# A change to a kernel

A Trainium2 kernel in Tile. Each change is traced through the code before it is run; then its result is given, and at the end why.

## The inputs

From the reference program:

~~~python
D_MODEL = 1024
BATCH = 1
SEQ = 2048
DEPTH = 1
DEC_BATCH = 8
DEC_SEQ = 4
PAST_LEN = 16384
PAGE_SIZE = 128
D_MIX = D_MODEL
GLA_HEADS = 4
GLA_DV = (D_MIX // 2) // GLA_HEADS
GLA_DK = GLA_DV // 2
GLA_KW = GLA_HEADS * GLA_DK
GLA_VW = GLA_HEADS * GLA_DV
GLA_GATE_RANK = 16
GLA_GATE_TAU = 16.0
SSD_INNER = D_MIX - GLA_VW
SSD_HEAD_DIM = 64
SSD_HEADS = SSD_INNER // SSD_HEAD_DIM
SSD_GROUPS = 2
SSD_STATE = 128
SSD_CONV = 4
SSD_CONV_CH = SSD_INNER + 2 * SSD_GROUPS * SSD_STATE
CHUNK = 64
MEM_LEN = 256
XA_HEADS = 4
XA_HEAD_DIM = D_MODEL // XA_HEADS
D_FF = -(-8 * D_MODEL // (3 * 256)) * 256
IN_SIZES = (GLA_KW, GLA_KW, GLA_VW, GLA_VW, GLA_GATE_RANK, SSD_INNER, SSD_CONV_CH, SSD_HEADS)
IN_COLS = sum(IN_SIZES)
EPS = 1e-6
kernel_name = 'hymba_gla_ssd_xmem_step'
~~~

The reference program's inputs, by name, type and shape:

~~~text
x_prompt: float32 [1, 2048, 1024]
x_sample: float32 [8, 4, 1024]
mem_prompt: float32 [1, 256, 1024]
state_gla: float32 [1, 8, 4, 64, 128]
state_ssm: float32 [1, 8, 8, 64, 128]
state_conv: float32 [1, 8, 3, 1024]
cache_mem_k: float32 [1, 8, 256, 4, 256]
cache_mem_v: float32 [1, 8, 256, 4, 256]
ln_mix_pre: float32 [1, 1024]
ln_mix_post: float32 [1, 1024]
w_in: float32 [1, 1024, 3096]
gla_gate_w2: float32 [1, 16, 256]
gla_gate_b: float32 [1, 256]
gla_norm_w: float32 [1, 128]
ssd_conv_w: float32 [1, 4, 1024]
ssd_conv_b: float32 [1, 1024]
ssd_dt_bias: float32 [1, 8]
ssd_A_log: float32 [1, 8]
ssd_D: float32 [1, 8]
ssd_norm_w: float32 [1, 512]
w_out: float32 [1, 1024, 1024]
ln_xa_pre: float32 [1, 1024]
ln_xa_post: float32 [1, 1024]
mem_norm_w: float32 [1, 1024]
w_xq: float32 [1, 1024, 1024]
w_xk: float32 [1, 1024, 1024]
w_xv: float32 [1, 1024, 1024]
w_xo: float32 [1, 1024, 1024]
ln_ffn_pre: float32 [1, 1024]
ln_ffn_post: float32 [1, 1024]
w_gate: float32 [1, 1024, 2816]
w_up: float32 [1, 1024, 2816]
w_down: float32 [1, 2816, 1024]
~~~

## The kernel

This version passes the check below. Parts that the changes do not touch are left out, as marked.

~~~python
from collections import deque
from contextlib import ExitStack
import numpy as np
import concourse.bass as bass
import concourse.tile as tile
from concourse import mybir
from concourse._compat import with_exitstack
from concourse.masks import make_identity
F32 = mybir.dt.float32
F32R = mybir.dt.float32r
I32 = mybir.dt.int32
AF = mybir.ActivationFunctionType
# ... lines 13 to 15 left out
P = 128
D = 1024
# ... lines 18 to 22 left out
FF = 2816
FT = FF // P
EPS = 1e-6
MEM = 256
AHEAD = 40
COLS = dict(gmix=KT, gxa=KT, gff=KT, gmem=KT, gate_b=2, glaw=1, convw=32, convb=8, dtb=8, alog=8, Dh=8, D=4, ssd_w=4)
def f(ap):
    return ap.bitcast(F32)
@with_exitstack
def hymba_kernel(ctx: ExitStack, tc: tile.TileContext, a: dict, o: dict, dbg: dict | None = None):
# ... lines 33 to 37 left out
    const = ctx.enter_context(tc.tile_pool(name="const", bufs=1))
    sctx = ctx.enter_context(ExitStack())
    samp = sctx.enter_context(tc.tile_pool(name="samp", bufs=1, side="right"))
    small = ctx.enter_context(tc.tile_pool(name="small", bufs=4))
    wctx = ctx.enter_context(ExitStack())
    wp = wctx.enter_context(tc.tile_pool(name="wp", bufs=2))
# ... lines 44 to 46 left out
    def mxt():
        return mx.tile([P, 512], F32, name="mx")
# ... lines 49 to 51 left out
    def step(q):
        while q:
            try:
                next(q[0])
                return
            except StopIteration:
                q.popleft()
# ... lines 59 to 61 left out
    NJ = seq // 256
# ... lines 63 to 85 left out
    last = [None]
    def wload(src, pieces=1, pool=None, raws=None):
        raw = (raws or wp).tile([P, 1024], F32, name="wraw", bufs=2)
        nc.sync.dma_start(out=raw, in_=src)
        hi, lo = ((pool or wp).tile([P, 1024], F32R, name=n, bufs=1 if pool else 3) for n in ("whi", "wlo"))
        w = 1024 // pieces
        with tc.high_priority(offset=AHEAD):
# ... lines 93 to 97 left out
    def three(ps, wh, wl, ah, al, start, stop, more=False):
        nc.tensor.matmul(ps, lhsT=wh, rhs=ah, start=start, stop=False, skip_group_check=more)
        nc.tensor.matmul(ps, lhsT=wh, rhs=al, start=False, stop=False, skip_group_check=more)
        nc.tensor.matmul(ps, lhsT=wl, rhs=ah, start=False, stop=stop, skip_group_check=more)
    def rstd_of(ss, n, width, rows=P, cols=1):
        ms = small.tile([P, 8], F32, name="ms")
        nc.vector.tensor_scalar(ms[:rows, :cols], ss, 1.0 / width, EPS, op0=ALU.mult, op1=ALU.add)
        rs = small.tile([P, 8], F32, name=n)
# ... lines 106 to 132 left out
        for j, ps in enumerate(pss):
# ... lines 134 to 148 left out
    def right_pool(name):
        return actx.enter_context(tc.tile_pool(name=name, bufs=1, side="right", reuse_waits="tile"))
# ... lines 151 to 159 left out
    def tokens(b):
# ... lines 161 to 167 left out
            sss = small.tile([P, 8], F32, name="ss")
# ... lines 169 to 177 left out
        ss = small.tile([P, 8], F32, name="ss")
# ... lines 179 to 192 left out
        rs = rstd_of(ss[:, 0:4], "rs", D, cols=4)
        if has_s:
            nc.vector.tensor_copy(rcol[:, 0:4], rs[:, 0:4])
        ps = mxt()
# ... lines 197 to 224 left out
        for kt in range(KT):
# ... lines 226 to 245 left out
    for _ in tokens(0):
# ... lines 247 to 253 left out
    ahead = const.tile([P, 8], F32, name="ahead")
# ... lines 255 to 274 left out
    wqk = tc.dram_tile([2, 4, P, 2, 512], F32, name="wqk")
    wvo = tc.dram_tile([2, 4, P, 2, 512], F32, name="wvo")
    kv = tc.dram_tile([2, 8, P, MEM], F32, name="kv")
    def memory():
      with ExitStack() as mctx:
        pm = mctx.enter_context(tc.tile_pool(name="pm", bufs=1, side="right"))
# ... lines 281 to 285 left out
        def load(q):
            r = mt_([P, 2, MEM], "memr", bufs=2)
            nc.scalar.dma_start(out=r, in_=a["memT"][q * 2 * P:(q + 1) * 2 * P].rearrange("(k p) m -> p k m", p=P))
            raws.append(r)
# ... lines 290 to 300 left out
        ss = mt_([P, 2], "mss")
# ... lines 302 to 311 left out
        rs = rstd_of(ss[:, 0:2], "rs", D, cols=2)
        ps = mxt()
# ... lines 314 to 320 left out
        for which, weights in enumerate((a["w_xk"], a["w_xv"])):
            for u in range(8):
                _, wh, wl = wload(weights[u], 2, pm if u % 2 else None, raws=pm)
# ... lines 324 to 333 left out
    wX = tc.dram_tile([3, 4, P, 4, 512], F32, name="wX")
# ... lines 335 to 351 left out
    def folds(which):
        pa2 = late["pa2"]
        def fold_qk(n, h, Kh, Kl):
            pss = [acct() for _ in range(2)]
            _, wh, wl = wload(a["w_xqT"][n, h])
# ... lines 357 to 368 left out
        def fold_vo(n, h, Vh, Vl):
            pss = [acct() for _ in range(2)]
            _, wh, wl = wload(a["w_xo"][n, h])
# ... lines 372 to 380 left out
        for h in range(4):
# ... lines 382 to 385 left out
            hi, lo = (pa2.tile([P, 2, MEM], F32R, name=n) for n in ("fh", "fl"))
# ... lines 387 to 392 left out
    def block(b):
# ... lines 394 to 403 left out
        def pieces(pss):
            if has_s:
                return [(pss[0][:, 0:272], 0, 272, False), (pss[1][:, 0:240], 272, 512, False), (pss[1][:, 240:272], 0, 32, True)]
            return [(pss[0], 0, 512, False)]
        def fm(u):
            _, wh, wl = w_first.pop() if w_first else wload(a["w_in_fm"][u])
# ... lines 410 to 418 left out
        def fm_narrow(u):
            raw = wp.tile([P, 1024], F32, name="wraw", bufs=2)
            nc.sync.dma_start(out=raw, in_=a["w_in_fm"][u])
            both = wp.tile([P, 1024], F32R, name="whi", bufs=3)
# ... lines 423 to 455 left out
        for pp, lo, hi, of_s in fm_narrow(12):
# ... lines 457 to 527 left out
        def tm(n):
            ps = [acct() for i in range(4)]
            psv = mxt() if has_s else None
            for u in range(4):
# ... lines 532 to 539 left out
                if has_s:
                    for kk in range(2):
                        kt = 2 * u + kk
                        g0 = (kt % 4) * 32
# ... lines 544 to 566 left out
        if has_s:
            side.append(s_turn(s_z, psv, pa.tile([P, 512], F32, name="xdt")[:NS]))
# ... lines 569 to 594 left out
        def ssd_first(c):
# ... lines 596 to 600 left out
            px = mxt()
# ... lines 602 to 632 left out
        def ssd_second(c, M, xdt, xw, xD, Bt):
# ... lines 634 to 651 left out
            ss = small.tile([P, 8], F32, name="ss")
            for g in range(2):
                junk = pa.tile([P, 256], F32, name="junk")
                nc.scalar.activation(junk, y[:, g * 256:(g + 1) * 256], AF.Square, accum_out=ss[:, g:g + 1])
            rs = rstd_of(ss[:, 0:2], "rs", 256, cols=2)
            for g in range(2):
                nc.vector.tensor_scalar(y[:, g * 256:(g + 1) * 256], y[:, g * 256:(g + 1) * 256], rs[:, g:g + 1], None, op0=ALU.mult)
            return y
        def chunks(first, second, tile0):
# ... lines 661 to 663 left out
            for c in range(NCH):
                if y is not None:
# ... lines 666 to 673 left out
        side.append(chunks(ssd_first, ssd_second, 4))
        step(side)
# ... lines 676 to 682 left out
        if b + 1 < NB:
            nxt.append(tokens(b + 1))
        q = pa2.tile([P, 2, BT], F32, name="q")
        k = pa2.tile([P, 2, BT], F32, name="k")
        for j in range(2):
            for pp, lo, hi, of_s in fm(8 + j):
                if of_s:
                    keep(s_q[:, j], pp, lo, hi, of_s)
                    continue
                nc.vector.scalar_tensor_tensor(q[:, j, lo:hi], pp, 0.125, dd[j][0][:, lo:hi], op0=ALU.mult, op1=ALU.mult)
# ... lines 693 to 695 left out
        for j in range(2):
            for pp, lo, hi, of_s in fm(10 + j):
                if of_s:
                    keep(s_k[:, j], pp, lo, hi, of_s)
                    continue
                nc.vector.tensor_tensor(k[:, j, lo:hi], pp, dd[j][1][:, lo:hi], op=ALU.mult)
# ... lines 702 to 717 left out
        def gla_first(c):
            cs = slice(c * CH, (c + 1) * CH)
# ... lines 720 to 734 left out
        def gla_second(c, am, kt_):
            cs = slice(c * CH, (c + 1) * CH)
# ... lines 737 to 753 left out
            for j in range(2):
                nc.vector.tensor_scalar(Sg[:, j], Sg[:, j], ebl[:, j, c:c + 1], None, op0=ALU.mult)
                nc.vector.scalar_tensor_tensor(Sg[:, j], pS[:, j * P:(j + 1) * P], el[:, j, c:c + 1], Sg[:, j], op0=ALU.mult, op1=ALU.add)
            ss = small.tile([P, 8], F32, name="ss")
            of = lambda h: po[h % 2][:, (h // 2) * P:(h // 2 + 1) * P]
            for h in range(4):
                nc.scalar.activation(v[c][:, h * P:(h + 1) * P], of(h), AF.Square, accum_out=ss[:, h:h + 1])
            rs = rstd_of(ss[:, 0:4], "rs", 128, cols=4)
            for h in range(4):
                y = gt[:, c, h * P:(h + 1) * P]
                nc.vector.scalar_tensor_tensor(y, of(h), rs[:, h:h + 1], y, op0=ALU.mult, op1=ALU.mult)
            return gt[:, c]
        side.append(chunks(gla_first, gla_second, 0))
        step(side)
    back.append(memory())
    step(back)
# ... lines 770 to 773 left out
    while side or last_folds:
        step(last_folds)
        step(side)
        step(last_folds)
# ... lines 778 to 782 left out
    hX = tc.dram_tile([seq, D], F32, name="hX")
    hXs = tc.dram_tile([NS, D], F32, name="hXs")
    sm2 = {}
    def sample_mixer():
      mixS, rsel, rmk = (sm2[n] for n in ("mixS", "rsel", "rmk"))
      with ExitStack() as mctx:
        pm = mctx.enter_context(tc.tile_pool(name="sm", bufs=1, side="right", reuse_waits="tile"))
# ... lines 790 to 797 left out
        blk = mt_([NS, NS], "blk")
        nc.vector.tensor_copy(blk.rearrange("p (r t) -> p r t", t=4), rsel.unsqueeze(2).broadcast_to([NS, NR, 4]))
        bm = mt_([NS, NS], "bm")
        nc.vector.tensor_tensor(bm, blk, triu[:NS, :NS], op=ALU.mult)
# ... lines 802 to 809 left out
        def stacked(shape, name, src, at, lo):
            t = mt_(shape, name, F32R)
            for g in at:
                nc.scalar.activation(t[32 * g:32 * g + 32], src, AF.Copy)
            nc.vector.tensor_tensor(t[32 * lo:32 * lo + 32], src, f(t)[0:32], op=ALU.subtract)
# ... lines 815 to 834 left out
        for i in range(8):
            c4 = cvs[:, i].rearrange("p (r t) -> p r t", t=4)
            nc.vector.tensor_scalar(c4, s_xbc[:, i, :, 0:4], convw[:, i, 0:1], convb[:, i:i + 1], op0=ALU.mult, op1=ALU.add)
            for j in range(1, 4):
                nc.vector.scalar_tensor_tensor(c4, s_xbc[:, i, :, j:j + 4], convw[:, i, j:j + 1], c4, op0=ALU.mult, op1=ALU.add)
        sxc = cvs
        silu(s_z, s_g, sxc)
        def sample_ssd():
# ... lines 843 to 847 left out
            nc.vector.tensor_tensor(dA, dt, ahead[:NS], op=ALU.mult)
# ... lines 849 to 853 left out
            nc.tensor.matmul(ps[0:NS, 8:16], lhsT=blk, rhs=dA, start=True, stop=True)
# ... lines 855 to 858 left out
            nc.vector.tensor_tensor(wd, ll, lc, op=ALU.subtract)
# ... lines 860 to 881 left out
            nc.vector.tensor_tensor(M, ps[0:NS, 0:256].rearrange("p (h t) -> p h t", t=NS), lc.unsqueeze(2).broadcast_to([NS, 8, NS]), op=ALU.subtract)
# ... lines 883 to 922 left out
            nc.vector.tensor_tensor(y, pyi[0:64, 0:256], y, op=ALU.add)
# ... lines 924 to 928 left out
            for g in range(2):
                for j in range(2):
                    nc.vector.scalar_tensor_tensor(yF[:, g, j], sxc[:, 2 * g + j], Dw[:, 2 * g + j:2 * g + j + 1], ps[:, j * 64 + g * NS:j * 64 + (g + 1) * NS], op0=ALU.mult, op1=ALU.add)
# ... lines 932 to 945 left out
            for r in range(NR):
# ... lines 947 to 954 left out
                nc.vector.tensor_tensor(so, so, ps, op=ALU.add)
                nc.gpsimd.dma_start(out=o["ssm_s"][r], in_=so)
                yield
        def sample_gla():
            b = mt_([P, 2, NS], "gb")
            pss = []
            for j in range(2):
                ps = mxt()
                nc.tensor.matmul(ps[:, 0:NS], lhsT=w2[:, j * P:(j + 1) * P], rhs=s_sp[0:16], start=True, stop=True)
                pss.append(ps)
            logsig(b, pss, mt_([P, 2, NS], "lsg"), NS)
            for j in range(2):
                nc.vector.tensor_tensor_scan(b[:, j], rst, b[:, j], 0.0, op0=ALU.mult, op1=ALU.add)
# ... lines 968 to 974 left out
            nc.vector.tensor_tensor(e3.rearrange("p j (r t) -> p j r t", t=4), b4[:, :, :, 3:4].broadcast_to([P, 2, NR, 4]), b4, op=ALU.subtract)
# ... lines 976 to 1002 left out
            ot = mt_([P, P], "got")
            ss = small.tile([P, 8], F32, name="ss")
            nc.scalar.activation(ot, po[:, 0:P], AF.Square, accum_out=ss[:, 0:1])
            rs = rstd_of(ss[:, 0:1], "rs", P)
            nc.vector.tensor_scalar(ot, po[:, 0:P], rs[:, 0:1], None, op0=ALU.mult)
# ... lines 1008 to 1017 left out
            for r in range(NR):
# ... lines 1019 to 1024 left out
                for h in range(4):
                    j, rows = h // 2, slice((h % 2) * 64, (h % 2) * 64 + 64)
                    nc.vector.scalar_tensor_tensor(Gr[rows, j], Gr[rows, j], ebl[rows, j, r:r + 1], ps[rows, h * P:(h + 1) * P], op0=ALU.mult, op1=ALU.add)
# ... lines 1028 to 1030 left out
        yield from sample_ssd()
        yield from sample_gla()
    def residual(parts, ss, rows, xs, of=None):
        st = small.tile([P, 8], F32, name="st", bufs=2)
        nc.vector.tensor_tensor(st[:rows, 0:1], ss[:rows, 0:1], ss[:rows, 1:2], op=ALU.add)
        rs = rstd_of(st[:rows, 0:1], "rs", D, rows=rows)
        for m, x, s in zip(parts, xs, of or parts):
            nc.vector.scalar_tensor_tensor(m[:rows], s[:rows], rs[:rows, 0:1], x[:rows], op0=ALU.mult, op1=ALU.add)
# ... lines 1039 to 1042 left out
    half = lambda t: [t[:, 0:512], t[:, 512:1024]]
    def s_proj(units, act, out, ss, gain):
        for n in range(2):
            ps = mxt()
            for u in range(4):
                w = ps_.tile([P, 1024], F32, name="sraw", bufs=2)
                nc.sync.dma_start(out=w, in_=units[n, u])
                for kk in range(2):
                    kt = 2 * u + kk
                    g0 = (kt % 4) * 32
                    nc.tensor.matmul(ps[g0:g0 + 32], lhsT=act[:, kt], rhs=w[:, kk * 512:(kk + 1) * 512], start=kt < 4, stop=kt >= 4,
                                     tile_position=(0, g0))
                yield
            sl = slice(n * 512, (n + 1) * 512)
            fold(out[:, sl], ps)
            if ss is not None:
                nc.scalar.activation(ps[:NS], out[:, sl], AF.Square, accum_out=ss[:NS, n:n + 1])
                ga = post_gain(ps_, "ga", gain, n)
                nc.vector.tensor_tensor(out[:, sl], out[:, sl], ga[:NS], op=ALU.mult)
    def s_T(src, gain, scale):
        t = ps_.tile([P, KT, NS], F32, name="sT", bufs=2)
        ps = mxt()
        for kt in range(KT):
            nc.tensor.transpose(ps[:, kt * NS:(kt + 1) * NS], src[:, kt * P:(kt + 1) * P], ident[:NS, :NS])
        pv = ps[:, 0:KT * NS].rearrange("p (k t) -> p k t", t=NS)
        if gain is not None:
            nc.vector.tensor_tensor(t, pv, gain.unsqueeze(2).broadcast_to([P, KT, NS]), op=ALU.mult)
# ... lines 1070 to 1074 left out
    def samples():
        nonlocal ps_
        yield from sample_mixer()
        with tc.tile_pool(name="ps", bufs=1, side="right", reuse_waits="tile") as ps_:
            for st in (s_mix, s_query, s_attend, s_out):
                yield from st()
    def s_mix():
        m = ps_.tile([NS, D], F32, name="s_h")
        ss = small.tile([P, 8], F32, name="s_sq", bufs=1)
        yield from s_proj(a["w_out"], sm2["mixS"], m, ss, "ln_mix_post")
        x = ps_.tile([NS, D], F32, name="s_x")
        nc.scalar.dma_start(out=x, in_=a["xs"])
        residual([m], ss, NS, [x])
        hn = ps_.tile([NS, D], F32, name="s_x")
        ss = small.tile([P, 8], F32, name="ss")
        nc.scalar.activation(hn, m, AF.Square, accum_out=ss[:NS, 0:1])
        rs = rstd_of(ss[:NS, 0:1], "rs", D, rows=NS)
        nc.vector.tensor_scalar(hn, m, rs[:NS, 0:1], None, op0=ALU.mult)
# ... lines 1093 to 1096 left out
    def s_query():
        q = ps_.tile([NS, D], F32, name="s_x")
        yield from s_proj(a["w_xq"], sv["hT"], q, None, None)
# ... lines 1100 to 1102 left out
    def s_attend():
# ... lines 1104 to 1121 left out
        nc.scalar.activation(p, psc[:, 0:MEM], AF.Exp, bias=nm[:, 0:1], accum_out=sm[:, 0:1])
# ... lines 1123 to 1125 left out
        ps = mxt()
# ... lines 1127 to 1145 left out
        ps = mxt()
# ... lines 1147 to 1152 left out
    def s_out():
        m = ps_.tile([NS, D], F32, name="s_x")
        ss = small.tile([P, 8], F32, name="s_sq", bufs=1)
        yield from s_proj(a["w_xo"], sv["oT"], m, ss, "ln_xa_post")
        residual([m], ss, NS, [sv["h"]])
# ... lines 1158 to 1166 left out
    pf, praw, pst = (ctx.enter_context(tc.tile_pool(name=n, bufs=1, reuse_waits="tile")) for n in ("pf", "praw", "pst"))
    rctx, xctx = (ctx.enter_context(ExitStack()) for _ in range(2))
    rp = rctx.enter_context(tc.tile_pool(name="rx", bufs=1, reuse_waits="tile"))
    px = xctx.enter_context(tc.tile_pool(name="px", bufs=1, side="right", reuse_waits="tile"))
    RW = 2048
    pg = pd = samp2 = s_f = None
    posts = []
    def tick():
        for g in list(posts):
            try:
                next(g)
            except StopIteration:
                posts.remove(g)
    NU = FT // 2
    xp = tc.dram_tile([7, NJ, P, 512], F32, name="xp")
# ... lines 1182 to 1184 left out
    aT = tc.dram_tile([NJ, P, NU, 512], F32, name="aT")
    wT = tc.dram_tile([4, P, NU, 512], F32, name="wT")
    yp = tc.dram_tile([NJ, P, 2048], F32, name="yp")
    BLOCKS = [list(range(j, min(j + 3, NJ))) for j in range(0, NJ, 3)]
    PARTS = [(0, 2), (2, 3), (5, 3), (8, 3)]
    AT = {"C11": 0, "C12": 1, "C21": 2, "C22": 3}
    KEEP = {"p0": "C11", "p2": "C12", "p3": "C22"}
    def stage():
        return pst.tile([P, 1024], F32, name="st", bufs=3)
    chain, seen = {}, [None]
    def pin(loose=False):
# ... lines 1196 to 1198 left out
        while k and traced[k - 1] is not seen[0]:
            k -= 1
            new.append(traced[k])
# ... lines 1202 to 1208 left out
    def sums(w, b1, b2, t):
        b = lambda t, i: t[:, i * w:(i + 1) * w]
        nc.vector.tensor_tensor(b(t, 0), b(b2, 0), b(b1, 0), op=ALU.subtract)
        nc.vector.tensor_tensor(b(t, 1), b(b2, 1), b(t, 0), op=ALU.subtract)
        yield
        nc.vector.tensor_tensor(b(b2, 0), b(b2, 1), b(b2, 0), op=ALU.subtract)
        nc.vector.tensor_tensor(b(b1, 1), b(b1, 1), b(t, 1), op=ALU.subtract)
    def pieces(w, b1, b2, t, dst):
        def put(i, t, at):
            nc.gpsimd.dma_start(out=dst(i), in_=t[:, at * w:(at + 1) * w])
        put(0, b1, 0)
        put(1, b1, 1)
        put(5, b2, 1)
        for _ in sums(w, b1, b2, t):
            put(3, t, 0)
            put(2, t, 1)
            yield
        put(4, b2, 0)
        put(6, b1, 1)
    def sample_chunk():
# ... lines 1229 to 1231 left out
        for half in range(2):
            h = pg.tile([P, D], F32, name="h", bufs=1)
            nc.sync.dma_start(out=h[:cw], in_=hXs[half * cw:(half + 1) * cw])
            yield
            yield
            ss = small.tile([P, 8], F32, name="ss")
            for n in range(2):
                junk = mxt()
                nc.scalar.activation(junk[:cw], h[:cw, n * 512:(n + 1) * 512], AF.Square, accum_out=ss[:cw, n:n + 1])
            nc.vector.tensor_tensor(ss[:cw, 2:3], ss[:cw, 0:1], ss[:cw, 1:2], op=ALU.add)
            rs = rstd_of(ss[:cw, 2:3], "rs", D, rows=cw)
            yield
            nc.vector.tensor_scalar(h[:cw], h[:cw], rs[:cw, 0:1], None, op0=ALU.mult)
# ... lines 1245 to 1249 left out
            nc.vector.tensor_tensor(t[half][:, 0:2 * w].rearrange("p (k t) -> p k t", t=cw), ps[:, 0:2 * w].rearrange("p (k t) -> p k t", t=cw),
                                    gff.unsqueeze(2).broadcast_to([P, KT, cw]), op=ALU.mult)
        yield from pieces(w, *t, lambda i: xps[i])
    def weight_sums(src, dst, u):
        b1, b2, t = (stage() for _ in range(3))
        for n, b in enumerate((b1, b2)):
# ... lines 1256 to 1258 left out
        for _ in sums(512, b1, b2, t):
# ... lines 1260 to 1263 left out
        nc.gpsimd.dma_start(out=dst[3][:, u], in_=b1[:, 512:1024])
        yield
    TURN = [0, 1, 3, 2, 5, 4, 6]
    class Unit:
        def __init__(self, src, n):
            self.w = n * P
            self.q = src(praw.tile([P, 2048], F32, name="raw", bufs=2))
            self.t, self.got = {}, {}
# ... lines 1272 to 1276 left out
        def hi(self, i):
            if i == 1:
                self.op("S1", 2, 3, ALU.add)
            if i == 3:
                self.op("S2", "S1", 0, ALU.subtract)
            if i == 2:
                self.op("S4", 1, "S2", ALU.subtract)
            if i == 5:
                self.op("S3", 0, 2, ALU.subtract)
# ... lines 1286 to 1289 left out
            hi, lo = s[:, 0:w], s[:, 512:512 + w]
            h3, l3 = (x.rearrange("p (k c) -> p k c", c=P) for x in (hi, lo))
            nc.scalar.activation(h3, v, AF.Copy)
            self.got[i] = hi, lo
            return lambda: nc.vector.tensor_tensor(l3, v, f(h3), op=ALU.subtract)
    def unit_x(src, j):
        def load(raw):
            nc.sync.dma_start(out=raw, in_=src[j])
            v = raw.rearrange("p (h u e t) -> p h u e t", h=2, e=2, t=P)
            return [v[:, i // 2, :, i % 2] for i in range(4)]
        return Unit(load, 4)
    def unit_g(u, m):
        def load(raw):
            nc.sync.dma_start(out=raw, in_=a["w_gu"][m, u].rearrange("p q c -> p (q c)"))
            return [raw[:, i * 512:(i + 1) * 512].rearrange("p (k c) -> p k c", c=P) for i in range(4)]
        return Unit(load, 4)
    def unit_d(p, j):
        u0, n = PARTS[p]
        def load(raw):
            r = raw[:, 0:n * 512]
            nc.sync.dma_start(out=r, in_=aT[j][:, u0:u0 + n].rearrange("p u c -> p (u c)"))
            v = r.rearrange("p (u e h t) -> p u e h t", e=2, h=2, t=P)
            return [v[:, :, i % 2, i // 2] for i in range(4)]
        return Unit(load, n)
# ... lines 1314 to 1342 stand in the diff
                    return
                made[0] += 1
                inside[k] = self.k, i
# ... lines 1346 to 1356 stand in the diff
        def part(i, k0, k1):
            def load(t):
                v = t[:, 0:(k1 - k0) * 512]
                nc.sync.dma_start(out=v.rearrange("p (k c) -> p k c", c=512), in_=srcs[i][:, k0:k1])
# ... lines 1361 to 1368 stand in the diff
        w = n * P + ws
        by = lambda r: r[:, 0:4 * w].rearrange("p (k w) -> p k w", w=w)
        def part(i, n0, n1):
            def load(t):
                v = t[:, 0:(n1 - n0) * 512]
                nc.sync.dma_start(out=v.rearrange("p (j c) -> p j c", c=512), in_=xp[i, js[n0]:js[n0] + n1 - n0].rearrange("j p c -> p j c"))
                return v.rearrange("p (j k c) -> p k j c", k=4, c=P), lambda r: by(r)[:, :, n0 * P:n1 * P].rearrange("p k (j c) -> p k j c", c=P)
            return load
        def sample_part(i):
            def load(t):
                v = t[:, 0:4 * ws]
                nc.sync.dma_start(out=v, in_=xps[i])
# ... lines 1381 to 1387 stand in the diff
        gain[src] = pool.tile([P, D], F32, name="ga")
        nc.sync.dma_start(out=gain[src], in_=a[src].broadcast_to([P, D]))
    def rows(j, m):
        return slice((2 * j + m) * P, (2 * j + m + 1) * P)
    def add_rows(t, src):
        nc.gpsimd.dma_start(out=t, in_=src, accum_op=ALU.add)
    def rstd_rows(ss):
        st = small.tile([P, 8], F32, name="sq3", bufs=4)
        nc.vector.tensor_tensor(st[:, 0:1], ss[:, 0:1], ss[:, 1:2], op=ALU.add)
        return rstd_of(st[:, 0:1], "rs", D)
    def scaled(y, rs, ga):
        nc.vector.scalar_tensor_tensor(y, y, rs[:, 0:1], ga, op0=ALU.mult, op1=ALU.mult)
    def pause(n):
        for _ in range(n):
            yield
    def quads(j, post, squares):
        y, ss, both = {}, {}, {}
        def ev(name, ps):
            m, n = divmod(AT[KEEP.get(name, name)], 2)
            if m not in y:
                y[m] = px.tile([P, D], F32, name="y", bufs=5)
                if squares:
                    ss[m] = small.tile([P, 8], F32, name="sq2", bufs=8)
            t = half(y[m])[n]
            if name in KEEP or name == "C21":
                nc.scalar.copy(t, ps)
            else:
                nc.vector.tensor_tensor(t, ps, t, op=ALU.add)
            if name in KEEP:
                return
            if squares:
                later.append(lambda: nc.scalar.activation(mxt(), t, AF.Square, accum_out=ss[m][:, n:n + 1]))
            if name in ("C12", "C21"):
                posts.append(post(j, m, y[m], ss.get(m), both))
        return ev
    def turned(u, by=None):
        ps = [mxt(), mxt()]
        for kt in range(KT):
            nc.tensor.transpose(ps[kt // 4][:, kt % 4 * P:(kt % 4 + 1) * P], u[:, kt * P:(kt + 1) * P], ident)
        for n in range(2):
            d = half(u)[n]
            if by is None:
# ... lines 1430 to 1432 left out
                    nc.scalar.activation(d[:, kk * P:(kk + 1) * P], ps[n][:, kk * P:(kk + 1) * P], AF.Copy, scale=by[:, kk:kk + 1])
            else:
                nc.vector.tensor_tensor(d.rearrange("p (k t) -> p k t", t=P), ps[n].rearrange("p (k t) -> p k t", t=P),
                                        by[:, 4:8].unsqueeze(2).broadcast_to([P, 4, P]), op=ALU.mult)
    def after_rows(j, m, y, ss, ga, x):
        yield
        yield
# ... lines 1440 to 1460 stand in the diff
    def after_scores(j, m, y, *_):
        yv = y.rearrange("p (h m) -> p h m", m=MEM)
        sm = small.tile([P, 8], F32, name="sm")
        nm = small.tile([P, 8], F32, name="nm")
        yield
        nc.vector.tensor_reduce(nm[:, 0:4], yv, axis=mybir.AxisListType.X, op=ALU.max, negate=True)
        for h0 in (0, 2):
            yield
            for hd in (h0, h0 + 1):
                nc.scalar.activation(yv[:, hd], yv[:, hd], AF.Exp, bias=nm[:, hd:hd + 1], accum_out=sm[:, hd:hd + 1])
        yield
        nc.vector.reciprocal(sm[:, 0:4], sm[:, 0:4])
        u = px.tile([P, D], F32, name="u", bufs=3)
        for hd in (1, 3, 0, 2):
            t = u[:, hd * MEM:(hd + 1) * MEM]
            if hd % 2:
                nc.vector.tensor_scalar(t, yv[:, hd], sm[:, hd:hd + 1], None, op0=ALU.mult)
            else:
                nc.scalar.activation(t, yv[:, hd], AF.Copy, scale=sm[:, hd:hd + 1])
        yield
        yield
        turned(u)
# ... lines 1483 to 1494 stand in the diff
            if i not in sg:
                sg[i] = pg.tile([P, 384], F32, name="sg", bufs=5)
            t = sg[i][:, 0:w]
            if name in KEEP:
                nc.scalar.copy(t, ps[:, 0:w])
            elif name == "C21":
                nc.scalar.activation(t, ps[:, 0:w], AF.Silu)
            else:
                nc.vector.tensor_tensor(t, ps[:, 0:w], t, op=ALU.add)
                later.append(lambda: nc.scalar.activation(t, t, AF.Silu))
        return ev
    def evac_up(sg, w, blk, u):
        t3 = {}
        js = BLOCKS[blk]
        n = len(js)
        og = pg.tile([P, 1536], F32, name="og")[:, 0:n * 512].rearrange("p (j q c) -> p j q c", q=4, c=P)
        by = lambda x: x[:, 0:n * P].rearrange("p (j c) -> p j c", c=P)
        def ev(name, ps):
# ... lines 1513 to 1519 left out
            if name != "C21":
                t = t3[name]
                nc.vector.tensor_tensor(t[:, 0:w], ps[:, 0:w], t[:, 0:w], op=ALU.add)
            nc.vector.tensor_tensor(og[:, :, i], by(t), by(s), op=ALU.mult)
            if w > n * P:
                nc.vector.tensor_tensor(s_f[:, 2 * u + i // 2, i % 2], t[:, n * P:w], s[:, n * P:w], op=ALU.mult)
            if name == "C21":
                nc.gpsimd.dma_start(out=aT[js[0]:js[0] + n, :, u].rearrange("j p c -> p j c"), in_=og.rearrange("p j q c -> p j (q c)"))
        return ev
    def after_down(j, m, y):
        add_rows(y, yp[j][:, m * D:(m + 1) * D])
        yield from pause(6)
        ss = small.tile([P, 8], F32, name="sq2", bufs=8)
        for n in range(2):
            nc.scalar.activation(mxt(), half(y)[n], AF.Square, accum_out=ss[:, n:n + 1])
        yield
        rs = rstd_rows(ss)
        yield
        scaled(y, rs, gain["ln_ffn_post"])
# ... lines 1539 to 1545 stand in the diff
        def ev(name, ps):
            m, n = divmod(AT[KEEP.get(name, name)], 2)
            if m not in y:
                y[m] = pd.tile([P, D], F32, name="y", bufs=7)
            t = half(y[m])[n]
            if name in KEEP or name == "C21":
                if z:
                    nc.vector.tensor_tensor(t, ps, half(z[m])[n], op=ALU.add)
                else:
                    nc.scalar.copy(t, ps)
            else:
# ... lines 1557 to 1569 stand in the diff
                    nc.gpsimd.dma_start(out=yp[j][:, m * D:(m + 1) * D], in_=y[m], **(dict(accum_op=ALU.add) if p else {}))
        return ev
    def samples_down():
        m = pd.tile([P, D], F32, name="m")[:NS]
        ss = small.tile([P, 8], F32, name="s_sq", bufs=1)
        ws = deque()
# ... lines 1576 to 1591 stand in the diff
                yield
            t = m[:, n * 512:(n + 1) * 512]
            fold(t, ps)
            yield
            nc.scalar.activation(ps[:NS], t, AF.Square, accum_out=ss[:NS, n:n + 1])
            yield
            nc.vector.tensor_tensor(t, t, half(gain["ln_ffn_post"])[n][:NS], op=ALU.mult)
            yield
        h = pd.tile([P, D], F32, name="y", bufs=7)[:NS]
        nc.sync.dma_start(out=h, in_=hXs)
        yield
        yield
        residual([m], ss, NS, [h])
        yield
        nc.sync.dma_start(out=o["ys"], in_=m[:NS])
        yield
    passes = [(kind, 0, list(range(NJ))) for kind in "osv"]
    passes += [("g", b, [(u, m) for u in range(NU) for m in range(2)]) for b in range(len(BLOCKS))]
    passes += [("d", p, list(range(NJ))) for p in range(len(PARTS))]
    RATES = {"o": (0, 9), "s": (0, 9), "v": (0, 0), "g": (5, 4), "d": (0, 8)}
    rate, due = [0, 0], [0, 0]
    aux = deque()
    flat2 = lambda w: w.rearrange("n u p k c -> n u p (k c)")
# ... lines 1615 to 1627 stand in the diff
            k, g, _ = work[n]
            kind, i, _ = passes[k]
            units[n] = unit_g(*g) if kind == "g" else unit_d(i, g) if kind == "d" else unit_x({"o": mixT, "s": xq, "v": pT}[kind], g)
    def enter(k):
        nonlocal pg, pd
        kind, i, _ = passes[k]
        rate[:] = RATES[kind]
        if kind == "o":
            gain_row(px, "ln_mix_post")
            for u in range(4):
                aux.append(weight_sums(lambda n, u=u: flat2(wqk)[n, u], wX[1], u))
        if kind == "s":
            for u in range(4):
                aux.append(weight_sums(lambda n, u=u: flat2(wvo)[n, u], wX[2], u))
        if kind == "v":
            gain_row(px, "ln_xa_post")
        if kind == "g":
            if i == 0:
                pg = fctx.enter_context(tc.tile_pool(name="pg", bufs=1, reuse_waits="tile"))
            for u in range(NU):
                if u % (len(BLOCKS) - 1) == i:
                    aux.append(weight_sums(lambda n, u=u: a["w_down"][n, u], wT, u))
        if kind == "d" and i == 0:
            fctx.close()
            pd = ctx.enter_context(tc.tile_pool(name="pd", bufs=1, reuse_waits="tile"))
            gain_row(pd, "ln_ffn_post")
            aux.append(samples_down())
            ring[:] = 8, pd
            made[0] = 7
    def leave_attention():
        nonlocal samp2, s_f
        xctx.close()
        samp2 = ctx.enter_context(tc.tile_pool(name="samp2", bufs=1, side="right", reuse_waits="tile"))
# ... lines 1661 to 1663 left out
        s_f = samp2.tile([P, FT, 2, NS // 2], F32, name="s_f")
        back.append(samples())
        back.append(sample_chunk())
    def before_loads(k):
        kind, i, _ = passes[k]
        if kind != "d":
            drain(aux)
        if kind == "g" and i + 2 == len(BLOCKS):
# ... lines 1672 to 1674 left out
    def change_rooms():
        nonlocal rp, RW
        rctx.close()
        RW = 1536
        made[0] = 0
        inside.clear()
        rp = ctx.enter_context(tc.tile_pool(name="rf", bufs=1, reuse_waits="tile"))
    order = []
    for n, (k, _, _) in enumerate(work):
        first = [(n, 0)]
        if n:
            first.insert(0 if begins[n] and k in (XG, GD) else 1, (n - 1, 6))
        order += first + [(n, i) for i in TURN[1:6]]
    order.append((len(work) - 1, 6))
    NAMES = {0: "p0", 1: "C11", 2: "p2", 3: "p3", 4: "C22", 5: "C12", 6: "C21"}
    fctx = ctx.enter_context(ExitStack())
    seen[0] = nc.cur_bb.bb.instructions[len(nc.cur_bb.bb.instructions) - 1]
    ahead_ = 4
    lo = [None]
    def part(e):
        if lo[0]:
            lo[0]()
            lo[0] = None
            n, i = order[e - 1]
            if i == 6:
                load_unit(n + 2)
# ... lines 1701 to 1722 stand in the diff
        if i == 0:
            cur = n
            if begins[n]:
                if coming:
# ... lines 1727 to 1751 stand in the diff
            banks[n, "B"] = accB.tile([P, 512], F32, name="accB")
        if i == 3:
            banks[n, "C"] = accC.tile([P, 512], F32, name="accC")
# ... lines 1755 to 1768 stand in the diff
        evs[n](NAMES[i], ps)
        todo, later[:] = list(later), []
# ... lines 1771 to 1782 stand in the diff
                due[1] -= 10
                step(aux)
        pin()
        due[0] += rate[0]
        while due[0] >= 10:
            due[0] -= 10
            step(back)
        pin(True)
        if samp2 is None and k == XG and not posts:
            leave_attention()
    while posts:
        tick()
# ... lines 1795 to 1807 left out
def layout(i):
# ... lines 1809 to 1823 left out
    return {
# ... lines 1825 to 1832 left out
        "ln_mix_post": i["ln_mix_post"], "ln_xa_post": i["ln_xa_post"], "ln_ffn_post": i["ln_ffn_post"],
        "w_in_fm": _fm(np.concatenate([wx, wq, wk, spec], axis=1)), "w_in_tm": _tm(np.concatenate([wz, wg, wv], axis=1)),
        "gla_gate_w2": i["gla_gate_w2"][0],
        "w_out": _tm(i["w_out"][0]), "w_xq": _tm(i["w_xq"][0]), "w_xqT": _tm(np.ascontiguousarray(i["w_xq"][0].T)), "w_xk": _fm(i["w_xk"][0]), "w_xv": _fm(i["w_xv"][0]),
        "w_xo": _tm(i["w_xo"][0]), "w_gu": np.stack([_quads(i["w_gate"][0]), _quads(i["w_up"][0])]), "w_down": _tm(i["w_down"][0]),
# ... lines 1838 to 1851 left out
def kernel(**inputs):
    import concourse.bacc as _bacc
    from concourse.bass_utils import run_bass_kernel_spmd as _run
# ... lines 1855 to 1858 left out
    for name, v in layout(inputs).items():
        arr = np.ascontiguousarray(v)
        arrays[f"in_{name}_dram"] = arr
        ins[name] = nc.dram_tensor(f"in_{name}_dram", arr.shape, mybir.dt.from_np(arr.dtype), kind="ExternalInput").ap()
    for name, shape in out_shapes(seq).items():
        outs[name] = nc.dram_tensor(f"out_{name}_dram", shape, F32, kind="ExternalOutput").ap()
# ... lines 1865 to 1867 left out
    got = r.results[0]
    return tuple(np.ascontiguousarray(t) for t in unlay({n: got[f"out_{n}_dram"] for n in outs}, seq))
~~~

## The check

Each version is built for the chip and then run in the instruction-level simulator with its race detector on. The run must end, and the outputs must be finite and agree with the reference within bounds. A version can fail by a data race, a semaphore race, a deadlock, NaN or inf, wrong values, a read of memory that it has not written, or a refusal by the build. The simulator fills memory that was never written with NaN and refuses most reads of bytes that still belong to an earlier tile. Tile gives a tile its slot at its first write; tiles of one tag take their slots in the order in which the code first writes them, while other ready work may be reordered; a deadlock over slots is found when the kernel is built.

## Change 1, to the kernel above

~~~diff
--- before.py
+++ after.py
@@ -1314,29 +1314,20 @@
     made, ring = [0], [7, None]
     inside, spent = {}, set()
     class Pieces:
-        def __init__(self, k, loads):
-            self.k, self.at, self.full = k, {}, set()
+        def __init__(self, k, loads, w, ahead):
+            self.k, self.w, self.at, self.full = k, w, {}, set()
             self.flat = [(i, n + 1 == len(loads[i]), ld) for i in TURN for n, ld in enumerate(loads[i])]
             self.n, self.lo, self.q = 0, None, deque()
+            for _ in range(ahead):
+                self.load()
         def load(self):
             n = self.n + len(self.q)
             if n < len(self.flat):
                 self.q.append(self.flat[n][2](stage()))
-        def smaller(self):
-            if self.lo:
-                self.lo()
-                self.lo = None
-                i, end, _ = self.flat[self.n - 1]
-                if end:
-                    self.full.add(i)
-                self.load()
-        def done(self):
-            return self.n == len(self.flat) and not self.lo
-        def step(self):
-            self.smaller()
+        def larger(self):
             if self.n == len(self.flat):
                 return
-            i, _, _ = self.flat[self.n]
+            i, end, _ = self.flat[self.n]
             if i not in self.at:
                 k = made[0] % ring[0]
                 if k in inside and inside[k] not in spent:
@@ -1346,11 +1337,27 @@
                 r = (ring[1] if k == 7 else rp).tile([P, 2 * RW], F32R, name=f"r{k}")
                 self.at[i] = r[:, 0:RW], r[:, RW:2 * RW]
             v, at = self.q.popleft()
-            hi, l = (at(r) for r in self.at[i])
+            hi, lo = (at(r) for r in self.at[i])
             nc.scalar.activation(hi, v, AF.Copy)
-            self.lo = lambda: nc.vector.tensor_tensor(l, v, f(hi), op=ALU.subtract)
             self.n += 1
-    def res_w(w, t, u0, n):
+            def smaller():
+                nc.vector.tensor_tensor(lo, v, f(hi), op=ALU.subtract)
+                if end:
+                    self.full.add(i)
+                self.load()
+            self.lo = smaller
+        def smaller(self):
+            if self.lo:
+                self.lo()
+                self.lo = None
+        def step(self):
+            self.larger()
+            self.smaller()
+        def done(self):
+            return self.n == len(self.flat)
+        def moving(self, i, k):
+            return [r[:, k * self.w:(k + 1) * self.w] for r in self.at[i]]
+    def pieces_w(k, w, t, u0, n):
         wd = lambda h, e: w[h, u0:u0 + n, :, e * 512:(e + 1) * 512].rearrange("u p c -> p u c")
         ts = lambda i: t[i][:, u0:u0 + n]
         srcs = [wd(0, 0), wd(0, 1), ts(1), ts(0), ts(2), wd(1, 1), ts(3)]
@@ -1361,8 +1368,8 @@
                 return v, lambda r: r[:, k0 * 512:k1 * 512]
             return load
         cuts = [(0, 2), (2, n)] if n > 2 else [(0, n)]
-        return [[part(i, *c) for c in cuts] for i in range(7)], 512
-    def res_g(blk):
+        return Pieces(k, [[part(i, *c) for c in cuts] for i in range(7)], 512, 3)
+    def pieces_g(k, blk):
         js = BLOCKS[blk]
         n = len(js)
         ws = NS // 2 if blk == len(BLOCKS) - 1 else 0
@@ -1381,7 +1388,7 @@
                 return v.rearrange("p (k c) -> p k c", c=ws), lambda r: by(r)[:, :, n * P:w]
             return load
         cuts = [(0, 2), (2, n)] if n > 2 else [(0, n)]
-        return [[part(i, *c) for c in cuts] + ([sample_part(i)] if ws else []) for i in range(7)], w
+        return Pieces(k, [[part(i, *c) for c in cuts] + ([sample_part(i)] if ws else []) for i in range(7)], w, 2 if k == XG else 3)
     gain = {}
     later = []
     def gain_row(pool, src):
@@ -1440,21 +1447,28 @@
         rs = rstd_rows(ss)
         yield
         scaled(y, rs, gain[ga])
-        add_rows(y, x[rows(j, m)])
-        yield from pause(4)
+        if x is None:
+            add_rows(y, hX[rows(j, m)])
+            yield from pause(4)
+        else:
+            nc.vector.tensor_tensor(y, y, x, op=ALU.add)
         nc.gpsimd.dma_start(out=hX[rows(j, m)], in_=y)
+        if x is not None:
+            yield
         s2 = small.tile([P, 8], F32, name="ss")
         for n in range(2):
             nc.scalar.activation(mxt(), half(y)[n], AF.Square, accum_out=s2[:, n:n + 1])
         yield
         rs = rstd_rows(s2)
         yield
-        u = px.tile([P, D], F32, name="u", bufs=3)
+        u = px.tile([P, D], F32, name="u", bufs=3) if x is None else x
         nc.scalar.activation(u, y, AF.Copy, scale=rs[:, 0:1])
         yield
         return u
     def after_mix(j, m, y, ss, _):
-        u = yield from after_rows(j, m, y, ss, "ln_mix_post", a["x"])
+        x = px.tile([P, D], F32, name="u", bufs=3)
+        nc.sync.dma_start(out=x, in_=a["x"][rows(j, m)])
+        u = yield from after_rows(j, m, y, ss, "ln_mix_post", x)
         turned(u)
         yield
         nc.gpsimd.dma_start(out=xq[j][:, m * D:(m + 1) * D], in_=u)
@@ -1483,12 +1497,24 @@
         yield
         nc.gpsimd.dma_start(out=pT[j][:, m * D:(m + 1) * D], in_=u)
     def after_values(j, m, y, ss, both):
-        u = yield from after_rows(j, m, y, ss, "ln_xa_post", hX)
+        u = yield from after_rows(j, m, y, ss, "ln_xa_post", None)
         turned(u, gff)
         both[m] = u
-        if m:
-            yield
-            yield from pieces(512, both[0], u, stage(), lambda i: xp[i, j])
+        yield
+        def put(i, t, at):
+            nc.gpsimd.dma_start(out=xp[i, j], in_=t[:, at * 512:(at + 1) * 512])
+        if m == 0:
+            put(1, u, 1)
+            put(0, u, 0)
+            return
+        put(5, u, 1)
+        t, b1 = stage(), both[0]
+        for _ in sums(512, b1, u, t):
+            put(3, t, 0)
+            put(2, t, 1)
+            yield
+        put(6, b1, 1)
+        put(4, u, 0)
     def evac_gate(sg, w):
         def ev(name, ps):
             i = AT[KEEP.get(name, name)]
@@ -1539,7 +1565,25 @@
         add_rows(y, hX[rows(j, m)])
         yield from pause(5)
         nc.gpsimd.dma_start(out=o["y"][rows(j, m)], in_=y)
-    def evac_d(p, j, z, h):
+    def after_direct(j, m, y, ss, h, last):
+        if not last:
+            yield
+        if last:
+            nc.scalar.activation(mxt(), half(y)[0], AF.Square, accum_out=ss[:, 0:1])
+            nc.vector.tensor_tensor(half(y)[1], half(y)[1], half(gain["ln_ffn_post"])[1], op=ALU.mult)
+            rs = rstd_rows(ss)
+            nc.vector.tensor_tensor(half(y)[0], half(y)[0], half(gain["ln_ffn_post"])[0], op=ALU.mult)
+            for n in (1, 0):
+                t = half(y)[n]
+                nc.vector.scalar_tensor_tensor(t, t, rs[:, 0:1], half(h)[n], op0=ALU.mult, op1=ALU.add)
+                nc.sync.dma_start(out=o["y"][rows(j, m), n * 512:(n + 1) * 512], in_=t)
+            return
+        rs = rstd_rows(ss)
+        yield
+        scaled(y, rs, gain["ln_ffn_post"])
+        nc.vector.tensor_tensor(y, y, h, op=ALU.add)
+        nc.sync.dma_start(out=o["y"][rows(j, m)], in_=y)
+    def evac_d(p, j, z, h, last):
         y = {}
         final = p == len(PARTS) - 1
         ss = [small.tile([P, 8], F32, name="sq2", bufs=8) for _ in range(2)] if z else None
@@ -1557,13 +1601,12 @@
                 nc.vector.tensor_tensor(t, ps, t, op=ALU.add)
             if name in KEEP:
                 return
-            if z:
-                nc.scalar.activation(mxt() if name == "C22" else ps, t, AF.Square, accum_out=ss[m][:, n:n + 1])
-                nc.vector.tensor_tensor(t, t, half(gain["ln_ffn_post"])[n], op=ALU.mult)
+            end = last and name == "C21"
+            if z and not end:
+                later.append(lambda: nc.scalar.activation(mxt(), t, AF.Square, accum_out=ss[m][:, n:n + 1]))
             if name in ("C12", "C21"):
                 if z:
-                    residual([y[m]], ss[m], P, [h[m]])
-                    nc.sync.dma_start(out=o["y"][rows(j, m)], in_=y[m])
+                    posts.append(after_direct(j, m, y[m], ss[m], h[m], end))
                 elif final:
                     posts.append(after_down(j, m, y[m]))
                 else:
@@ -1576,16 +1619,17 @@
         def load(i):
             if i < 2 * FT:
                 n, kt = divmod(i, FT)
-                w = pd.tile([P, 512], F32, name="w", bufs=3)
+                w = pd.tile([P, 512], F32, name="w", bufs=5)
                 nc.sync.dma_start(out=w, in_=a["w_down"][n, kt // 2, :, (kt % 2) * 512:(kt % 2 + 1) * 512])
                 ws.append(w)
-        load(0)
-        load(1)
+        for i in range(4):
+            load(i)
+        yield
         yield
         for n in range(2):
             ps = mxt()
             for kt in range(FT):
-                load(n * FT + kt + 2)
+                load(n * FT + kt + 4)
                 g0 = (kt % 4) * 32
                 nc.tensor.matmul(ps[g0:g0 + 32], lhsT=s_f[:, kt].rearrange("p h t -> p (h t)"), rhs=ws.popleft(),
                                  start=kt < 4, stop=kt >= FT - 4, tile_position=(0, g0))
@@ -1615,13 +1659,13 @@
     work = [(k, g, len(gs) - n) for k, (_, _, gs) in enumerate(passes) for n, g in enumerate(gs)]
     begins = [n == 0 or work[n - 1][0] != k for n, (k, _, _) in enumerate(work)]
     XG, GD = 3, 3 + len(BLOCKS)
-    def stays(k):
+    def pieces_of(k):
         kind, i, _ = passes[k]
         if kind == "g":
-            return res_g(i)
+            return pieces_g(k, i)
         if kind == "d":
-            return res_w(a["w_down"], wT, *PARTS[i])
-        return res_w(*{"o": (a["w_out"], wX[0]), "s": (flat2(wqk), wX[1]), "v": (flat2(wvo), wX[2])}[kind], 0, 4)
+            return pieces_w(k, a["w_down"], wT, *PARTS[i])
+        return pieces_w(k, *{"o": (a["w_out"], wX[0]), "s": (flat2(wqk), wX[1]), "v": (flat2(wvo), wX[2])}[kind], 0, 4)
     units = {}
     def load_unit(n):
         if n < len(work):
@@ -1701,22 +1745,14 @@
         if e < len(order):
             n, i = order[e]
             lo[0] = units[n].hi(i)
-    def pieces_of(k):
-        loads, width[k] = stays(k)
-        p = Pieces(k, loads)
-        for _ in range(2 if k == XG else 3):
-            p.load()
-        return p
-    width = {}
     now, coming = pieces_of(0), None
     load_unit(0)
     load_unit(1)
-    for e in range(ahead_):
+    for e in range(7):
         now.step()
-        now.step()
-        part(e)
+        if e < ahead_:
+            part(e)
     evs, banks, held = {}, {}, {}
-    z = h = None
     for e, (n, i) in enumerate(order):
         k, g, left = work[n]
         kind, b, gs = passes[k]
@@ -1727,25 +1763,31 @@
                     now, coming = coming, None
                 enter(k)
             held[n] = now
-            w = width[k]
+            w = now.w
             if kind == "g":
                 if g[1] == 0:
                     sg = {}
                 evs[n] = evac_gate(sg, w) if g[1] == 0 else evac_up(sg, w, b, g[0])
             elif kind == "d":
-                if n + 1 == len(work):
-                    z, h = [stage(), stage()], [stage(), pd.tile([P, D], F32, name="m")]
+                z = h = None
+                if n + 2 >= len(work):
+                    if n + 2 == len(work):
+                        k8 = made[0] % 8
+                        r = f((ring[1] if k8 == 7 else rp).tile([P, 2 * RW], F32R, name=f"r{k8}"))
+                        rooms = [r[:, c * D:(c + 1) * D] for c in range(3)] + [pd.tile([P, D], F32, name="m")]
+                        rooms += [stage() for _ in range(3)] + [pd.tile([P, D], F32, name="y", bufs=7)]
+                    z, h = [rooms.pop(0), rooms.pop(0)], [rooms.pop(0), rooms.pop(0)]
                     for m in range(2):
                         nc.sync.dma_start(out=z[m], in_=yp[g][:, m * D:(m + 1) * D])
                         nc.sync.dma_start(out=h[m], in_=hX[rows(g, m)])
-                evs[n] = evac_d(b, g, z, h)
+                evs[n] = evac_d(b, g, z, h, n + 1 == len(work))
             else:
                 evs[n] = quads(g, *{"o": (after_mix, True), "s": (after_scores, False), "v": (after_values, True)}[kind])
             if left == 2 and k + 1 < len(passes):
                 before_loads(k)
                 coming = pieces_of(k + 1)
         nt = PARTS[b][1] if kind == "d" else 4
-        w = width[k]
+        w = held[n].w
         if i == 0:
             banks[n, "A"] = accA.tile([P, 512], F32, name="accA")
         if i == 1:
@@ -1755,14 +1797,14 @@
         ps = banks[n, {1: "B", 3: "C", 5: "C"}.get(i, "A")]
         while i not in held[n].full:
             held[n].step()
-        (sh, sl), (rh, rl) = units[n].got[i], held[n].at[i]
+        sh, sl = units[n].got[i]
         start = i in (0, 1, 3)
         for kt in range(nt):
-            ks, c = slice(kt * P, (kt + 1) * P), slice(kt * w, (kt + 1) * w)
-            three(ps[:, 0:w], sh[:, ks], sl[:, ks], rh[:, c], rl[:, c], start and kt == 0, kt == nt - 1, not start)
+            ks = slice(kt * P, (kt + 1) * P)
+            three(ps[:, 0:w], sh[:, ks], sl[:, ks], *held[n].moving(i, kt), start and kt == 0, kt == nt - 1, not start)
         if i == 6 and n + 1 < len(work) and begins[n + 1] and k + 1 == XG:
             change_rooms()
-            for _ in range(4):
+            for _ in range(2):
                 coming.step()
         if left == 1:
             spent.add((k, i))
@@ -1771,12 +1813,16 @@
         for fn in todo:
             fn()
         part(e + ahead_)
-        p = coming if work[cur][2] == 1 and work[cur][0] + 1 != XG else now if begins[cur] else None
+        p = coming if work[cur][2] == 1 else now if begins[cur] else None
+        if p and p is coming and work[cur][0] + 1 == XG:
+            p = None
         if p:
-            p.step()
-            if k == XG and begins[cur]:
+            p.larger()
+        tick()
+        if p:
+            p.smaller()
+            if p.k == XG:
                 p.step()
-        tick()
         if kind == "d" or not coming and now.done():
             due[1] += rate[1]
             while due[1] >= 10:
~~~

### Trace

**Step 1. Hunks in order.**
- `Pieces`: takes `w` and `ahead`, loads ahead in `__init__`, splits `step` into `larger` (ACT copy) and `smaller` (DVE subtract, then the next `load`). Tags `st` and `r0..r7`.
- `pieces_w` and `pieces_g` return `Pieces`; ahead is 3, or 2 for XG.
- `after_rows`/`after_mix`: the residual comes from a `u` tile of `px`, loaded on SP, and `u` is then written over it.
- `after_values`: the seven `xp` puts are spread over both row halves.
- `after_direct`, `evac_d`: the post for preloaded units becomes a generator; squares go to `later`.
- `samples_down`: `w` bufs 3 to 5.
- Setup: seven whole steps. Main loop: the last two units preload `z`, `h` from a spare `r` tile, `m`, `st`, `y`; `moving`; `larger`, `tick`, `smaller`.

**Step 2. Can `Pieces` pop an empty queue or leave a subtraction untraced?**
`load` uses `n = self.n + len(self.q)`. With ahead 3: three queued, `larger` pops one and sets `n` to 1, `smaller` loads index 1+2=3. At the end the guard `if n < len(self.flat)` stops the loads. For XG the queue swings between 2 and 1. `done()` ignores a pending `lo`, but every printed `larger` is followed by `smaller` in the same trip, and `tick()` between them steps no `Pieces`. `hi`, `lo`, `i`, `end` are locals of each `larger` call, so the closure cannot see later values. Closed by `self.lo = smaller` being consumed before the next `larger`.

**Step 3. Are pieces full in time, or does `while i not in held[n].full` spin?**
An o, s or v pass has 7×2=14 flats. A unit's trips are (n,0), (n-1,6), 1, 3, 2, 5, 4. Seven flats are made in the previous pass's last unit (for the o pass, in setup), then one per trip. Piece j needs 2j+2 flats by position about j+1, when about 7+j+1 exist; in an s or v pass j=6 needs 14 and has 14, in the o pass it has 13, since unit 0 has no (n-1,6) trip, and the while loop covers any shortfall.
In ring 7 a room is barred until `inside[k]` is in `spent`. r6 waits for the old (n,6), spent at the new unit's position 1; piece 6 is not consumed until the following unit. No spin.

For XG, `change_rooms()` clears `inside` and two steps make flats 0 and 1, so piece 0 is full for the next trip. Then `if p.k == XG: p.step()` gives two flats a trip.

For GD, n=2 gives seven flats. `(n-1,6)` stands before (n,0), so the last gate/up unit's 6 is spent and the seventh flat is made before `enter` sets `made[0] = 7`. The counter therefore does not cut a pass in half.

**Step 4. Stage slots: three `st` slots against new orders.**
Could a `stage()` in `tick` need a slot whose release is the `smaller` behind it? The risk is `t, b1 = stage(), both[0]` between `larger` and `smaller`. In XG, live stages at `tick` are the one being split plus one queued; `t` is the third. After `smaller` the split one is free, so the next load has a slot. `t` lives two ticks; the next trip holds split, queued and `t`: three. Units are about seven trips apart, so two `t` do not meet. In the v pass, the resident pieces are finished by the end of unit 0, before the first `t`. `weight_sums` runs only under `not coming and now.done()`. Ahead 2 for XG is what keeps this open.

**Step 5. `u` slots in `after_mix`, now taken at the first tick.**
The ticks: 0 load, 1, 2 `rs`, 3 scale/add/hX, 4 squares, 5 `rs`, 6 `u`, 7 `turned`, 8 the `xq` write. Posts start at positions 5 and 8, then 12 and 15. At 12: the first (ends 13), second and third live, three. At 15: the second (ends 16), third and fourth, three. `bufs=3` suffices exactly.
Is the in-place reuse right? `x` is read by the add at tick 3 and overwritten by `nc.scalar.activation(u, y, ...)` at tick 6; Tile orders the WAR. Values agree: the old code added the same `a["x"]` rows by DMA.

**Step 6. `after_values` puts.**
Old content: 0 and 1 are b1's halves, 5 b2's second, 3 and 2 t's halves after the first part of `sums`, 4 b2's first half and 6 b1's second after the rest. New: m=0 puts 1 and 0 from u; m=1 puts 5, then 3 and 2 at the yield, then 6 and 4. All seven are present. `sums` rewrites `b1[1]` only after put 1 is traced, a tracked WAR. `both[0]` is set before m=1 reaches it, as m=0's post starts three trips earlier. The reader `pieces_g` loads block 0 when j=6 begins; it names j=0..2, whose puts are already traced.

**Step 7. The spare `r` tile: does it land on a live resident piece?**
It ignores `inside`. Made indices: down part 0 fills r0..r6, then made=7. Part 1 is 7..13: rooms 7,0..5. Part 2 is 14..20: 6,7,0..4. Part 3 is 21..27: 5,6,7,0,1,2,3. So made=28 and `k8` is 4; r4 held part 2's piece 6, spent long before j=6. Width `2 * RW` = 3072 = three 1024-wide rooms. The DMA writes through `f(...)`, F32 bytes, and no matmul reads them. Distinct from every live piece.

**Step 8. `m`, `st`, `y` rooms.**
`m` has one slot, shared with `samples_down`. By j=6 of the last part some 210 trips at 8/10 give 168 aux steps; about 60 are needed (some yields are left out). `aux` was drained before the down passes. The three stages are first written at j=7, when part 3's pieces are done and nothing else in the down passes stages.
`y`, 7 slots: at (7,0) the live ones are j4's second (its post ends about then), j5's two, j6's two, the `h` tile and j7's first: seven. j7's second comes three trips later, after j4's is released. It fits tightly.

**Step 9. `after_direct` arithmetic and order.**
`ev` adds `z` on p0, p2, p3 and C21, then adds the rest. Squares go to `later`, and `for fn in todo` runs before `tick()`, so `ss[m]` holds both columns before `rstd_rows`. `t`, `m`, `n` are per-call locals. For the final C21, C22 (trip i=4) already squared half 1 into column 1; the generator squares half 0 into column 0 before multiplying by the gain, then forms `t*rs + h`. The values match `residual`. PSUM scratch from `mxt()` is written as fp32 by ACT, legal by the Trainium skill's PSUM page.

**Step 10. The rest.**
`samples_down` keeps four loaded and adds one before `popleft`: five, matching `bufs=5`, 4 KiB more in `pd`. The total cannot be formed, as several pools are left out. `moving` gives the same k·w slice as before. `width` has no user left in the diff; `XG` is set before the first `pieces_of`. What `pin` records is left out.

**Step 11. Weighing.**
No fault followed from any step. What remains is possible only: the 4 KiB in `pd`, and the exact slot fits of `u` and `y` under `pin`, which would show as a build refusal or a deadlock. The riskiest new access is the uncounted `r{k8}` tile, closed by `k8 = made[0] % 8` = 4, a room part 3 does not use. The forecast is that the version passes.

Verdict before the run: it passes the check (chance of passing: 80 in 100).

### Result

The version passed the check.

## Why change 1 passed

A near version deadlocked:

~~~text
DeadlockException: Deadlock detected!
Tile st_24303 (needed by I-24304, InstDMACopy from kernel.py::1622) is waiting for a slot of tag 'st' (without tag= or offset=, a tile's tag is its name) of pool 'pst' (bufs=3); all of that tag's slots are held by st_24283, st_24285, st_24287.
Tile s_24385 (needed by I-24386, InstActivation from kernel.py::1292) is waiting for a slot of tag 's' (without tag= or offset=, a tile's tag is its name) of pool 'pf' (bufs=4); all of that tag's slots are held by s_24329, s_24344, s_24354, s_24370.
If the tiles on a line above must be live at the same time, raise bufs= for their tag or give some of them another tag.
[cut]
~~~

From that version to this one:

~~~diff
--- before.py
+++ after.py
@@ -1618,10 +1618,11 @@
         ws = deque()
         def load(i):
-            if i < 2 * NU:
-                w = stage()
-                nc.sync.dma_start(out=w, in_=a["w_down"][i // NU, i % NU])
+            if i < 2 * FT:
+                n, kt = divmod(i, FT)
+                w = pd.tile([P, 512], F32, name="w", bufs=5)
+                nc.sync.dma_start(out=w, in_=a["w_down"][n, kt // 2, :, (kt % 2) * 512:(kt % 2 + 1) * 512])
                 ws.append(w)
-        load(0)
-        load(1)
+        for i in range(4):
+            load(i)
         yield
         yield
@@ -1629,11 +1630,8 @@
             ps = mxt()
             for kt in range(FT):
-                if kt % 2 == 0:
-                    load(n * NU + kt // 2 + 2)
+                load(n * FT + kt + 4)
                 g0 = (kt % 4) * 32
-                nc.tensor.matmul(ps[g0:g0 + 32], lhsT=s_f[:, kt].rearrange("p h t -> p (h t)"), rhs=half(ws[0])[kt % 2],
+                nc.tensor.matmul(ps[g0:g0 + 32], lhsT=s_f[:, kt].rearrange("p h t -> p (h t)"), rhs=ws.popleft(),
                                  start=kt < 4, stop=kt >= FT - 4, tile_position=(0, g0))
-                if kt % 2:
-                    ws.popleft()
                 yield
             t = m[:, n * 512:(n + 1) * 512]
~~~

The near version broke in `samples_down`. In the down passes it is stepped even while the next part's pieces wait, because the gate reads `if kind == "d" or not coming and now.done()`. At `left == 2`, `coming = pieces_of(k + 1)` with ahead 3 fills all three `st` slots, and they free only as `larger` and `smaller` split the pieces later.

The near version drew its sample weights from the same tag, by `w = stage()`. Its message shows this: `st_24303`, needed by the DMA of that `load`, waits while `st_24283`, `st_24285` and `st_24287` hold every slot. Their even spacing suggests three back-to-back loads, likely the `Pieces` prefetch; the message does not name the owner. Tile `s_24385`, likely a stationary tile from `hi`, then waits too, likely because matmuls traced after the blocked sample work cannot free the `s` slots.

Here `w = pd.tile([P, 512], F32, name="w", bufs=5)` has its own tag: four loaded at first, a fifth before each `ws.popleft()`, so five slots suffice. The rule, from the message and the code: a tag's slots are shared by everything that draws on it.

On a chip. No chip run of this version is shown, and a pass in the simulator leaves that open.

The trace in hindsight. The forecast was right. Step 10 held the deciding line, "five, matching `bufs=5`", but only as a count; no step asked what `samples_down` would do on the `st` tag beside the three prefetched pieces. Step 4's "`weight_sums` runs only under `not coming and now.done()`" leaves out the `drain(aux)` in `before_loads`, before `pieces_of`; at these rates `aux` is already empty there, so the statement holds here. Most other numbers recount, among them `k8` = 28 % 8 = 4, 210 trips giving 168 steps, and 2 × 2 KiB = 4 KiB in `pd`. Step 8 is false where it says that "some yields are left out": the printed code and the diff together hold all of `samples_down`, and they count 56 yields, near its 60. Step 6's "three trips earlier" is two for j=7, whose piece 6 stands before the first trip of XG; its order still holds. The pass settles the doubts of step 11 for this build: `pd` fits, and the `u` and `y` slots do not deadlock.

To carry over. When background work that runs beside a prefetch needs staging tiles, check whether it draws on the prefetch's tag: if the prefetch alone fills that tag's slots and they free only behind the work in the order of issue, give the work its own tag, sized for loads ahead plus the one in use, or raise `bufs=` for the shared tag.
